# Attention and RWKV layer with paged decode and feed-forward, in fp32

A Trainium2 kernel in Tile, and a series of changes to it. Each change is traced through the code, then its result is given.

The kernel processes 512 prefill tokens and 8 decode tokens through RWKV heads, attention heads, gates and a feed-forward part. Dense products run on the PE as three products of high and low float32r parts, and the PSUM results of the input projections are evacuated with the `RSTD` scale. The list `PLAN['ORD']` names the segments: `prep`, `solve` and `scan` for the chunked RWKV recurrence, `attn` for prefill attention, and `K`, `snew`, `soft`, `V` for decode over cache pages. Working tiles share slots by tag (`T2R`, `T2A`, `Q4`) in the pool `wk`, and PSUM tiles of the pool `psp` share the tags `SR`, `SA`, `SB`, `SC` and `D`. Tile derives the semaphores from the tile accesses, hands slots of a tag out in code order, and lets other ready work be reordered by priority.

## The inputs

The reference program's inputs, by name, type and shape:

~~~text
x_prompt: float32 [1, 512, 1024]
x_sample: float32 [8, 1, 1024]
cache_k: float32 [1, 80, 128, 4, 128]
cache_v: float32 [1, 80, 128, 4, 128]
page_table: int32 [8, 8]
state_wkv: float32 [1, 8, 8, 64, 64]
state_shift: float32 [1, 8, 1792]
norm_mix: float32 [1, 1024]
w_in: float32 [1, 1024, 5376]
q_gain: float32 [1, 64]
k_gain: float32 [1, 64]
lambda_q1: float32 [1, 64]
lambda_k1: float32 [1, 64]
lambda_q2: float32 [1, 64]
lambda_k2: float32 [1, 64]
attn_out_gain: float32 [1, 128]
w_pa: float32 [1, 512, 1024]
shift_mu: float32 [1, 1792]
w0: float32 [1, 512]
w2: float32 [1, 64, 512]
a0: float32 [1, 512]
a2: float32 [1, 64, 512]
g2: float32 [1, 128, 512]
k_k: float32 [1, 512]
k_a: float32 [1, 512]
r_k: float32 [1, 8, 64]
gn_w: float32 [1, 512]
gn_b: float32 [1, 512]
w_pb: float32 [1, 512, 1024]
w_out: float32 [1, 1024, 1024]
norm_ffn: float32 [1, 1024]
w_gate: float32 [1, 1024, 2816]
w_up: float32 [1, 1024, 2816]
w_down: float32 [1, 2816, 1024]
~~~

## The kernel

This version passes the check below. Parts that the changes do not touch are left out, as marked.

~~~python
import math
from contextlib import ExitStack
import numpy as np
import concourse.bass as bass
import concourse.tile as tile
from concourse import mybir
F32 = mybir.dt.float32
F32R = mybir.dt.float32r
I32 = mybir.dt.int32
AF = mybir.ActivationFunctionType
ALU = mybir.AluOpType
AX = mybir.AxisListType
PSUM = bass.MemoryType.PSUM
DRAM = bass.MemoryType.DRAM
D = 1024
T = 520
TP = 512
NB = 8
HF = 260
WA, WB = 348, 176
WC = 2 * T - 2 * WA
H = 4
RH = 8
DFF = 2816
NF = DFF // 128
NPOOL = 80
NPG = 8
C = 32
SLOPE = [2.0 ** (-2 * (i + 1)) for i in range(H)]
CDEC = math.exp(-0.5)
NEG = -1.0e30
EPS = 1e-6
GN_EPS = 64e-5
LAM0 = 0.8 - 0.6 * math.exp(-0.3 * 0)
PV = {}
# ... lines 36 to 40 left out
NPV = _n
CC = {"eps": 0, "gneps": 1, "ln256": 2, "slope": 3, "nslope": 4, "c0": 5, "c1": 6}
NCC = 7
EPSV = {"eps": EPS, "gneps": GN_EPS}
def PI(p):
    return (p % 2) * 4 + p // 2
def host_consts():
# ... lines 48 to 66 left out
    sb[:, 1024:] = np.where(b[:, None] == np.arange(8)[None, :], 0.0, NEG)
    c["sbias"] = sb
    bh = b * 4 + h
    c["sel"] = (bh[:, None] == np.arange(32)[None, :]).astype(f)
    m = (np.arange(8)[:, None] == (np.arange(32) // 4)[None, :]).astype(f).reshape(1, 256)
    c["bmask"] = np.ascontiguousarray(np.broadcast_to(m, (128, 256)))
    pb, ph = (p % 32) // 4, p % 4
    sv = (pb[:, None, None] == np.arange(8)[None, None, :]) & (ph[:, None, None] == np.arange(4)[None, :, None])
    c["selv"] = sv.astype(f).reshape(128, 32)
    cc = np.zeros((128, NCC), f)
    cc[:, 0] = EPS
    cc[:, 1] = GN_EPS
    cc[:, 2] = 8 * math.log(2.0)
    hh = (p // 2) % 4
    cc[:, 3] = np.array(SLOPE)[hh]
    cc[:, 4] = -np.array(SLOPE)[hh]
    cc[:, 5] = (p % 2 == 0)
    cc[:, 6] = (p % 2 == 1)
    c["cc"] = cc
    return c
PLAN = {'ORD': ['lora', 'q', 'snq', 'prep0', 'prep1', 'prep2', 'prep3', 'svec', 'solve', 'srwkv', 'k', 'snew', 'K0', 'v', 'ak',
         'attn0', 'attn1', 'K1', 'K2', 'attn2', 'K3', 'K4', 'K5', 'K6', 'K7', 'soft', 'V0', 'V1', 'scan',
         'V2', 'attn3', 'V3', 'gate14', 'gate2', 'V4', 'V5', 'V6', 'V7', 'sout', 'gate3', 'gate0', 'gate4', 'gate5',
         'gate6', 'gate7', 'gate9', 'gate10', 'gate8', 'gate1', 'gate13', 'gate11', 'gate12', 'gate15', 'fin',
         'rout'],
 'FIRST': 'RRCB',
 'PRE': 1,
 'PR': {'lora': 3298,
        'snq': 2076,
        'solve': 1848,
        'srwkv': 1570,
        'ak': 3233,
        'snew': 1650,
        'V0': 616,
        'V1': 626,
        'V2': 636,
        'V3': 646,
        'V4': 656,
        'V5': 666,
        'V6': 676,
        'V7': 686,
        'sout': 1276,
        'gate0': 782,
        'gate6': 23,
        'gate7': 3309,
        'gate9': 3154,
        'gate1': 3621,
        'gate13': 2732,
        'fin': 619,
        'rout': 2429},
 'W': {'gate0': 'p',
       'gate1': 'p',
       'gate10': 'p',
       'gate11': 'p',
       'gate12': 'p',
       'gate13': 'p',
       'gate14': 'p',
       'gate15': 'p',
       'gate2': 'p',
       'gate3': 'p',
       'gate4': 'p',
       'gate5': 'p',
       'gate6': 'p',
       'gate7': 'p',
       'gate8': 'p',
       'gate9': 'p',
       'k': 'd',
       'lora': 'd',
       'prep0': 'p',
       'prep1': 'p',
       'prep2': 'p',
       'prep3': 'p',
       'q': 'p',
       'v': 'p',
       'pab': 'd'}}
BUFS = {'Q4': 4,
 'T2R': 13,
 'T2A': 16,
 'T2D': 2,
 'raw': 2,
 'w': 2,
 'D': 2,
 'pc': 2,
 'SR': 2,
 'SA': 2,
 'SB': 1,
 'SC': 1}
def body(ctx, tc, A):
    nc = tc.nc
    act, dve, pool, pe, sp = nc.scalar, nc.vector, nc.gpsimd, nc.tensor, nc.sync
    cst = ctx.enter_context(tc.tile_pool(name="cst", bufs=1))
    wp = ctx.enter_context(tc.tile_pool(name="wp", bufs=2))
    xp = ctx.enter_context(tc.tile_pool(name="xp", bufs=1))
    dp = ctx.enter_context(tc.tile_pool(name="dp", bufs=1, space=DRAM))
    p1 = ExitStack()
    psp = p1.enter_context(tc.tile_pool(name="psp", bufs=1, space=PSUM))
    c1 = p1.enter_context(tc.tile_pool(name="c1", bufs=1))
    wk = p1.enter_context(tc.tile_pool(name="wk", bufs=1))
    wload_eng = [dve]
    def Q4(st, name):
        return wk.tile([128, 1040], F32, tag="Q4", bufs=BUFS["Q4"], name=name)
    def T2(st, name, dt=F32):
        return wk.tile([128, T], dt, tag="T2" + st, bufs=BUFS["T2" + st], name=name)
    def SM(st, name, shape, bufs=2):
        return wk.tile(list(shape), F32, tag="sm" + st + name, bufs=bufs, name=name)
    def PS(st):
        return psp.tile([128, 512], F32, tag="S" + st, bufs=BUFS["S" + st], name="ps" + st)
    def PS32(st):
        return PS(st)[:, :32].rearrange("p (h b) -> p h b", h=4)
    def dram(name, shape):
        return dp.tile(shape, F32, name=name)
    gd = dram("gd", [128, 32, 32])
    bkd = dram("bkd", [8, 128, 512])
    vtd = dram("vtd", [512, 512])
    wrd = dram("wrd", [8, 128, 4, 128])
    bvd = dram("bvd", [128, 4, 520])
    td = dram("td", [128, 32, 32])
# ... lines 184 to 188 left out
    def load(pool_, name, rows=128):
        a = A[name]
        t = pool_.tile([rows] + list(a.shape[1:]), F32, name="c_" + name)
        sp.dma_start(out=t, in_=a)
        return t
    def tload(st, name, rows=128):
        t = T2(st, "c_" + name)[0:rows, :TP]
        sp.dma_start(out=t, in_=A[name])
        return t
    with tc.high_priority():
        PVT = load(cst, "pv")
        CCT = load(cst, "cc")
        ONES = load(cst, "ones")
    RSTD = cst.tile([128, T], F32, name="RSTD")
    def pv(name, i=0, w=1):
        a = PV[name][0] + i
        return PVT[:, a:a + w]
    def cc(name):
        return CCT[:, CC[name]:CC[name] + 1]
    def bc(ap, n):
        return ap.unsqueeze(2).to_broadcast([ap.shape[0], ap.shape[1], n])
    def wload(src, ncol):
        eng = wload_eng[0]
        with tc.high_priority():
            raw = wp.tile([128, 1024], F32, tag="raw", bufs=BUFS["raw"], name="raw")
            sp.dma_start(out=raw[:, :ncol], in_=src)
            r = []
            for o in range(0, ncol, 512):
                n = min(512, ncol - o)
                hi = wp.tile([128, 512], F32R, tag="whi", bufs=BUFS["w"], name="whi")
                act.copy(out=hi[:, :n], in_=raw[:, o:o + n])
                lo = wp.tile([128, 512], F32R, tag="wlo", bufs=BUFS["w"], name="wlo")
                eng.tensor_tensor(out=lo[:, :n], in0=raw[:, o:o + n], in1=hi.bitcast(F32)[:, :n], op=ALU.subtract)
                r += [(hi[:, i:i + 128], lo[:, i:i + 128]) for i in range(0, n, 128)]
        return r
    HALF = [slice(0, HF), slice(HF, T)]
    def dense_half(ps, wts, xhl, c, first=True, last=True):
        n = len(wts)
        for k in range(n):
            whi, wlo = wts[k]
            xhi, xlo = xhl[k]
            for j, (w, x) in enumerate(((whi, xhi), (whi, xlo), (wlo, xhi))):
                pe.matmul(out=ps, lhsT=w, rhs=x[:, c], start=(first and k == 0 and j == 0),
                          stop=(last and k == n - 1 and j == 2))
    first = list(PLAN["FIRST"])
    def PD():
        if first:
            return PS(first.pop(0))[:, :HF]
        return psp.tile([128, 512], F32, tag="D", bufs=BUFS["D"], name="psD")[:, :HF]
    def dense(wts, xhl, evac):
        for c in HALF:
            ps = PD()
            dense_half(ps, wts, xhl, c)
            with tc.high_priority():
                evac(ps, c)
    def split(src, hi, lo, scale=None):
        if scale is None:
            act.copy(out=hi, in_=src)
            dve.tensor_tensor(out=lo, in0=src, in1=hi.bitcast(F32), op=ALU.subtract)
        else:
            act.activation(out=hi, in_=src, func=AF.Copy, scale=scale)
            dve.scalar_tensor_tensor(out=lo, in0=src, scalar=scale, in1=hi.bitcast(F32), op0=ALU.mult, op1=ALU.subtract)
    tb = {"cur": None, "used": []}
    def lut(**kw):
        with tc.issue_after(tb["cur"].ins):
            i = act.activation(**kw)
        tb["used"].append(i)
        return i
    def table(name):
        with ExitStack() as es:
            for i in tb["used"]:
                es.enter_context(tc.issue_after(i.ins))
            tb["cur"] = act.preload_act_table_set(name)
        tb["used"] = []
    LNEXP, SIGM = "natural_log_exp_and_others", "sigmoid_and_others"
# ... lines 264 to 276 left out
    def scaled(name, w, f):
        t = cst.tile([128, w], F32, name="sc_" + name)
        dve.tensor_scalar(out=t, in0=pv(name, 0, w), scalar1=f, scalar2=None, op0=ALU.mult)
        return t
    X = xp.tile([128, 8, 2 * T], F32R, tag="X", name="X")
    XHI, XLO = X[:, :, :T], X[:, :, T:]
    xhl = [(XHI[:, k, :], XLO[:, k, :]) for k in range(8)]
    early = {}
    def x_stage():
# ... lines 286 to 289 left out
        for k in range(8):
            xt = T2("R", "xt")
            with tc.high_priority():
                sp.dma_start(out=xt, in_=A["xT"][:, k, :])
            if k == PLAN["PRE"]:
                early[24] = wload(A["w_in"][24], 1024)
            split(xt, XHI[:, k, :], XLO[:, k, :], gm[:, k:k + 1])
            sq = xa if k == 0 else T2("A", "xsq")
            act.activation(out=sq, in_=xt, func=AF.Square)
# ... lines 299 to 305 left out
    BLK = load(c1, "blk")
    IDENT = load(c1, "ident")
    SHS = load(c1, "shs")
    TRI = load(c1, "tri")
    MASKG = load(c1, "maskg")
    W2A = tload("R", "w2a", 65)
    A2 = tload("R", "a2p")
    OMU = c1.tile([128, 14], F32, name="OMU")
    dve.tensor_scalar(out=OMU, in0=pv("mu", 0, 14), scalar1=-1.0, scalar2=1.0, op0=ALU.mult, op1=ALU.add)
    OKA = c1.tile([128, 4], F32, name="OKA")
    dve.tensor_scalar(out=OKA, in0=pv("k_a", 0, 4), scalar1=-1.0, scalar2=1.0, op0=ALU.mult, op1=ALU.add)
    def proj(n, dst):
        def evac(ps, c):
            dve.tensor_tensor(out=dst[:, c], in0=ps, in1=RSTD[:, c], op=ALU.mult)
        dense(early.pop(n, None) or wload(A["w_in"][n], 1024), xhl, evac)
    def rw_tile(j, dst):
        pc = wk.tile([128, T + 8], F32, tag="pc", bufs=BUFS["pc"], name="pc")
        pool.memset(pc[:, 0:1], 0.0)
        proj(12 + j, pc[:, 1:T + 1])
        act.dma_start(out=A["o_shift"][:, j, :], in_=pc[:, TP:T + 1])
        tm = T2("D", "mixt")
        act.activation(out=tm, in_=pc[:, 1:T + 1], func=AF.Copy, scale=OMU[:, j:j + 1])
        dve.scalar_tensor_tensor(out=dst[:, :TP], in0=pc[:, 0:TP], scalar=pv("mu", j), in1=tm[:, :TP], op0=ALU.mult, op1=ALU.add)
        dve.scalar_tensor_tensor(out=dst[:, TP:], in0=SHS[:, j, :], scalar=pv("mu", j), in1=tm[:, TP:], op0=ALU.mult, op1=ALU.add)
    SGX = c1.tile([128, T], F32, name="SGX")
    sg, aT = [], []
    aS = SM("R", "aS", [128, 4, NB], 1)
    def lora():
        table(SIGM)
        m24 = T2("R", "m24")
# ... lines 336 to 364 left out
    DT = c1.tile([128, 16, 4], F32, name="DT")
    G = c1.tile([128, 8, 8, 64], F32, name="G")
    AT = c1.tile([128, 4, 512], F32, name="AT")
    TT = c1.tile([128, 4, 8, 32], F32, name="TT")
    KRV = c1.tile([128, 3, 4, NB], F32, name="KRV")
    KK2 = scaled("k_k", 4, -0.5)
    def prep(hp):
        tiles = []
        for i, j in enumerate((4, 0, 8)):
            t = T2("R", "krv"[i] + "T")
            rw_tile(j + hp, t)
            pool.tensor_copy(out=KRV[:, i, hp, :], in_=t[:, TP:])
            tiles.append(t[:, :TP])
            yield
        kv, rv, vv = tiles
        e12, e3 = [], T2("R", "e3")[:, :TP]
        for q in range(2):
# ... lines 382 to 388 left out
            e = e.rearrange("p (c i t) -> p c i t", i=2, t=C)
            act.copy(out=DT[:, 8 * q:8 * q + 8, hp], in_=e[:, :, 1, C - 1])
            e12.append(e)
        inv, nt = T2("R", "kinv")[:, :TP], T2("R", "knt")[:, :TP]
# ... lines 393 to 408 left out
            def ch(x):
                return x[:, q * 256:(q + 1) * 256].rearrange("p (c t) -> p c t", t=C)
# ... lines 411 to 418 left out
        for h2 in range(2):
            r0, h = 64 * h2, 2 * hp + h2
            ps = PS("R").rearrange("p (a c) -> p a c", a=8)
            for p in range(8):
                for e in range(2):
                    c = slice(64 * e, 64 * e + 64)
                    pe.matmul(out=ps[c, PI(p), :], lhsT=bkp[p // 4][r0:r0 + 64, p % 4, c], rhs=arp[p // 4][r0:r0 + 64, p % 4, c],
                              start=True, stop=True)
            dve.tensor_tensor(out=G[:, h], in0=ps, in1=MASKG.unsqueeze(1).to_broadcast([128, 8, 64]), op=ALU.mult)
# ... lines 428 to 431 left out
        for q in range(2):
            pool.tensor_tensor(out=bks[q], in0=bks[q], in1=bc(DT[:, 8 * q:8 * q + 8, hp], 64), op=ALU.mult)
            act.dma_start(out=wrd[4 * q:4 * q + 4, :, hp, :].rearrange("a p c -> p a c"), in_=arp[q])
            act.copy(out=ac[:, q * 256:(q + 1) * 256].rearrange("p (c t) -> p c t", t=C), in_=ars[q][:, :, 0, :])
        ps = PS("R")
        for g in range(4):
            pe.transpose(out=ps[:, g * 128:(g + 1) * 128], in_=ac[:, g * 128:(g + 1) * 128], identity=IDENT)
        act.copy(out=AT[:, :, hp * 128:(hp + 1) * 128], in_=ps.rearrange("p (g c) -> p g c", g=4))
        for q in range(2):
            ps = PS("R")
            for i in range(4):
                pe.transpose(out=ps[:, i * 128:(i + 1) * 128], in_=bkp[q][:, i, :], identity=IDENT)
            t = T2("R", "bst")[:, :TP]
            act.copy(out=t, in_=ps)
            act.dma_start(out=bkd[4 * q:4 * q + 4, :, hp * 128:(hp + 1) * 128].rearrange("a p c -> p a c"),
                          in_=t.rearrange("p (a c) -> p a c", a=4))
# ... lines 448 to 450 left out
        t = T2("R", "vst")[:, :TP]
        act.copy(out=t, in_=ps)
        act.dma_start(out=vtd[:, hp * 128:(hp + 1) * 128].rearrange("(a p) c -> p a c", p=128), in_=t.rearrange("p (a c) -> p a c", a=4))
        dve.scalar_tensor_tensor(out=kp, in0=rv, scalar=pv("r_k", hp), in1=kp, op0=ALU.mult, op1=ALU.mult)
# ... lines 455 to 458 left out
    SV = c1.tile([128, 5, 64], F32, name="SV")
    SVV = c1.tile([128, 32], F32, name="SVV")
    def sample_vec():
        kS, rS, vS = KRV[:, 0], KRV[:, 1], KRV[:, 2]
        vec = SM("R", "vec", [128, 4, 5, NB], 1)
        def s32(name):
            return SM("R", name, [128, 4, NB], 1)
# ... lines 466 to 478 left out
        dve.tensor_tensor(out=vec[:, :, 2, :], in0=kks, in1=kS, op=ALU.mult)
        pool.tensor_copy(out=vec[:, :, 3, :], in_=rS)
        pool.tensor_copy(out=vec[:, :, 4, :], in_=vS)
        dve.tensor_tensor(out=ksq, in0=rS, in1=bc(pv("r_k", 0, 4), NB), op=ALU.mult)
        dve.tensor_tensor(out=ksq, in0=ksq, in1=vec[:, :, 2, :], op=ALU.mult)
# ... lines 484 to 486 left out
        dve.tensor_tensor(out=bvs, in0=ps, in1=vS, op=ALU.mult)
        act.dma_start(out=bvd[:, :, TP:], in_=bvs)
        ps = PS("R")
        for hp in range(4):
            pe.transpose(out=ps[0:40, hp * 128:(hp + 1) * 128], in_=vec[:, hp, :, :], identity=IDENT)
        svt = T2("R", "svt")
        act.copy(out=svt[0:40, :TP], in_=ps[0:40, :])
        act.dma_start(out=sd, in_=svt[0:40, :TP])
        sdv = sd.rearrange("(v b) (h j) -> (b h) v j", b=8, j=64)
        sdi = sd.rearrange("(v b) (h i j) -> v i (b h) j", b=8, i=2, j=32)
        for i in range(2):
            act.dma_start(out=SV[64 * i:64 * i + 64, 0:4, :], in_=sdv[:, 0:4, :])
            act.dma_start(out=SV[64 * i:64 * i + 64, 4, :], in_=wd.rearrange("b (h j) -> (b h) j", j=64))
            act.dma_start(out=SVV[64 * i:64 * i + 64, :], in_=sdi[4, i])
    STB = [c1.tile([128, 4, 64], F32, name=f"STB{i}") for i in range(2)]
    WZ = [c1.tile([128, 2, 4, 2, 2, 32], F32, name=f"WZ{i}") for i in range(2)]
    for t in WZ:
        for i in range(2):
            pool.memset(t[64 * (1 - i):64 * (1 - i) + 64, i], 0.0)
    def solve():
        au = Q4("R", "au")[:, :1024].rearrange("p (s t) -> p s t", t=C)
        act.dma_start(out=au, in_=gd)
        rr = Q4("R", "rr")[:, :1024]
        pool.memset(rr, 0.0)
        pool.memset(rr[:, 0:1024:33], 1.0)
        rr = rr.rearrange("p (s t) -> p s t", t=C)
        tmpr = Q4("R", "tmpr")
        for s in range(C - 1):
            n, m = s + 1, C - 1 - s
            tv = tmpr[:, :n * m].rearrange("p (a b) -> p a b", b=m)
            dve.tensor_tensor(out=tv, in0=rr[:, 0:n, s:s + 1].to_broadcast([128, n, m]),
                              in1=au[:, s:s + 1, s + 1:C].to_broadcast([128, n, m]), op=ALU.mult)
            dve.tensor_tensor(out=rr[:, 0:n, s + 1:C], in0=rr[:, 0:n, s + 1:C], in1=tv, op=ALU.add)
        act.dma_start(out=td, in_=rr)
        for e in range(2):
            for pp in range(2):
                r0 = 32 * (2 * pp + e)
                u0 = 64 * e + 32 * pp
                act.dma_start(out=TT[r0:r0 + 32].rearrange("s g h t -> s (g h) t"), in_=td[u0:u0 + 32].rearrange("u s t -> s u t"))
    YBN = []
    GNW = scaled("gn_w", 4, -1.0 / 128)
    def gnorm(y, rows, c0):
# ... lines 529 to 533 left out
        sq = wk.tile([128, TP], F32, tag="gsq", bufs=1, name="gsq")[0:rows]
# ... lines 535 to 546 left out
    def sample_rwkv():
        sa, ysr = SM("R", "sa", [128, 32], 1), SM("R", "ysr", [128, 32], 1)
        def vb(i):
            return SV[:, i:i + 1, :].to_broadcast([128, 8, 64])
        for q in range(4):
            c = slice(8 * q, 8 * q + 8)
            S = T2("R", "S")[:, :TP].rearrange("p (i j) -> p i j", j=64)
            tmp = T2("R", "Stmp")[:, :TP].rearrange("p (i j) -> p i j", j=64)
            act.dma_start(out=S, in_=A["wkv"][:, c, :])
            pool.tensor_tensor(out=tmp, in0=S, in1=vb(0), op=ALU.mult)
            dve.tensor_reduce(out=sa[:, c], in_=tmp, axis=AX.X, op=ALU.add)
            pool.tensor_tensor(out=S, in0=S, in1=vb(4), op=ALU.mult)
            pool.tensor_tensor(out=tmp, in0=bc(sa[:, c], 64), in1=vb(1), op=ALU.mult)
            pool.tensor_tensor(out=S, in0=S, in1=tmp, op=ALU.add)
            pool.tensor_tensor(out=tmp, in0=bc(SVV[:, c], 64), in1=vb(2), op=ALU.mult)
            pool.tensor_tensor(out=S, in0=S, in1=tmp, op=ALU.add)
            act.dma_start(out=A["o_wkvs"][:, c, :], in_=S)
            pool.tensor_tensor(out=tmp, in0=S, in1=vb(3), op=ALU.mult)
            dve.tensor_reduce(out=ysr[:, c], in_=tmp, axis=AX.X, op=ALU.add)
        act.dma_start(out=yd, in_=ysr)
        ys = wk.tile([128, TP], F32, tag="yg", bufs=2, name="ys")
# ... lines 568 to 570 left out
        gnorm(ys, 8, TP)
    st = {}
    def scan_ak(g):
        uvs = []
        ps = PS("R")
        for pp in range(2):
# ... lines 577 to 579 left out
            for e in range(2):
                k = slice(64 * e + 32, 64 * e + 64)
                act.dma_start(out=uv[k, :TP], in_=vtd[p * 64 + e * 32:p * 64 + e * 32 + 32, :])
            for h in range(8):
                for e in range(2):
                    k, o = slice(64 * e + 32, 64 * e + 64), 32 * (2 * pp + e)
                    pe.matmul(out=ps[o:o + 32, h * 64:h * 64 + 64], lhsT=G[k, h, PI(p), 0:32], rhs=uv[k, h * 64:h * 64 + 64],
                              start=True, stop=True)
        ak = T2("R", "ak")[:, :TP]
        act.copy(out=ak, in_=ps)
        return ak, uvs
    def scan_u0(g, ak):
        ps = PS("R")
        for h in range(8):
            for cc4 in range(4):
                k = slice(32 * cc4, 32 * cc4 + 32)
                pe.matmul(out=ps[k, h * 64:h * 64 + 64], lhsT=TT[k, g, h, :], rhs=ak[k, h * 64:h * 64 + 64], start=True, stop=True)
        u0 = T2("R", "u0")[:, :TP]
        act.copy(out=u0, in_=ps)
        return u0
    def scan_w(p):
        g, pp = p // 2, p % 2
        bt = T2("R", "bt")
        act.dma_start(out=bt[:, :TP], in_=bkd[p])
        wr = WZ[p % 2]
        for i in range(2):
            q = slice(64 * i, 64 * i + 64)
            act.dma_start(out=wr[q, i].rearrange("p h e i t -> p h (e i t)"), in_=wrd[p, q])
        for e in range(2):
            k = slice(32 * (2 * pp + e), 32 * (2 * pp + e) + 32)
            ps = PS("R")[:, :128].rearrange("p (h x) -> p h x", h=4)
            for h in range(8):
                o = 64 * (h % 2)
                pe.matmul(out=ps[o:o + 64, h // 2, :], lhsT=AT[k, g, h * 64:h * 64 + 64], rhs=TT[k, g, h, :], start=True, stop=True)
            for i in range(2):
                q = slice(64 * i, 64 * i + 64)
                act.copy(out=wr[q, i, :, e, 0, :], in_=ps[q])
        return bt, wr
    def scan_chain(p, bt, wr, uv, u0):
        pp = p % 2
        b0 = 64 * pp
        if pp == 0:
            st["y"] = wk.tile([128, TP], F32, tag="yg", bufs=2, name="yg")
        yg = st["y"]
        for e in range(2):
            c = 2 * p + e
            r0, w0 = 64 * e, 32 * (2 * pp + e)
            if c > 0:
                old = st["S"]
                sc = PS("C")
                for h in range(8):
                    pe.matmul(out=sc[r0:r0 + 64, h * 64:h * 64 + 64], lhsT=wr[:, h % 2, h // 2, e, :, :], rhs=old[:, h // 2, :],
                              start=True, stop=True)
                dve.tensor_tensor(out=uv[r0:r0 + 32, :TP], in0=sc[r0:r0 + 32, :], in1=u0[w0:w0 + 32, :], op=ALU.add)
                act.copy(out=yg[b0 + 32 * e:b0 + 32 * e + 32, :TP], in_=sc[r0 + 32:r0 + 64, :])
            else:
                dve.tensor_copy(out=uv[r0:r0 + 32, :TP], in_=u0[w0:w0 + 32, :])
                pool.memset(yg[0:32, :], 0.0)
            ps = PS("C")[:, :256].rearrange("p (h x) -> p h x", h=4)
            for h in range(8):
                j0 = 64 * (h % 2)
                pe.matmul(out=ps[j0:j0 + 64, h // 2, :], lhsT=bt[r0:r0 + 64, h * 64:h * 64 + 64],
                          rhs=uv[r0:r0 + 64, h * 64:h * 64 + 64], start=True, stop=True)
            new = STB[c % 2]
            if c > 0:
                dve.tensor_tensor(out=new, in0=ps, in1=st["SD"], op=ALU.add)
            else:
                dve.tensor_copy(out=new, in_=ps)
            st["S"] = new
            if c < 15:
                SD = SM("R", "SD", [128, 4, 64])
                dve.tensor_tensor(out=SD, in0=new, in1=bc(DT[:, c + 1, :], 64), op=ALU.mult)
                st["SD"] = SD
    def scan_post(p, uv):
        g, b0 = p // 2, 64 * (p % 2)
        yg = st["y"]
        ps = PS("R")
        for h in range(8):
            for e in range(2):
                k, o = slice(64 * e, 64 * e + 64), b0 + 32 * e
                pe.matmul(out=ps[o:o + 32, h * 64:h * 64 + 64], lhsT=G[k, h, PI(p), 32:64], rhs=uv[k, h * 64:h * 64 + 64],
                          start=True, stop=True)
# ... lines 662 to 665 left out
        if p == 7:
            act.dma_start(out=A["o_wkvp"], in_=st["S"])
    qT, kA = [], []
    QS = c1.tile([128, 4, NB], F32, name="QS")
    KS = c1.tile([128, 4, NB], F32, name="KS")
    def qk_proj(lst, n0, h, gain, xs, nm):
        x = T2("A", nm)
        lst.append(x)
        proj(n0 + h, x)
        pool.tensor_copy(out=xs[:, h, :], in_=x[:, TP:])
        y, t = T2("A", "qsq")[:, :TP], T2("A", "qnt")[:, :TP]
        act.activation(out=t, in_=x[:, :TP], func=AF.Square)
        ps = PS("A")
        pe.matmul(out=ps, lhsT=BLK, rhs=t, start=True, stop=True)
        rsq(y, t, ps, 64.0, "eps")
        dve.scalar_tensor_tensor(out=x[:, :TP], in0=x[:, :TP], scalar=gain(h), in1=y, op0=ALU.mult, op1=ALU.mult)
    def qk_norm_s(x, gain):
        y, t = SM("A", "s32", [128, 4, NB]), SM("A", "t32", [128, 4, NB])
        act.activation(out=t, in_=x, func=AF.Square)
        ps = PS32("A")
        pe.matmul(out=ps, lhsT=BLK, rhs=t, start=True, stop=True)
        rsq(y, t, ps, 64.0, "eps")
        for h in range(4):
            dve.scalar_tensor_tensor(out=x[:, h, :], in0=x[:, h, :], scalar=gain(h), in1=y[:, h, :], op0=ALU.mult, op1=ALU.mult)
    GQ = c1.tile([128, 4], F32, name="GQ")
    for h in range(4):
        act.mul(out=GQ[:, h:h + 1], in_=pv("q_gain"), mul=-0.125 / SLOPE[h] / 128)
    GK = scaled("k_gain", 1, -1.0 / 128)
    def gq(h):
        return GQ[:, h:h + 1]
    def gk(h):
        return GK
    CF = c1.tile([128, 2], F32, name="CF")
    CFS = c1.tile([128, 1], F32, name="CFS")
    GO = c1.tile([128, 1], F32, name="GO")
    def lam():
        LV = T2("A", "lamv")[:, :256].rearrange("p (a b c) -> p a b c", a=2, b=2)
# ... lines 703 to 713 left out
    OHI, OLO = [], []
    def onorm(src, hi, lo, sq, t, ps):
        act.activation(out=t, in_=src, func=AF.Square)
        pe.matmul(out=ps, lhsT=ONES, rhs=t, start=True, stop=True)
        rsq(sq, t, ps, 128.0, "eps")
        dve.scalar_tensor_tensor(out=sq, in0=src, scalar=GO, in1=sq, op0=ALU.mult, op1=ALU.mult)
        split(sq, hi, lo)
    def v_proj(h):
        vh = T2("A", "vh")
        proj(8 + h, vh)
        act.dma_start(out=A["o_v"][:, h, :], in_=vh)
        ps = PS("A")
        for kb in range(4):
            pe.transpose(out=ps[:, kb * 128:(kb + 1) * 128], in_=vh[:, kb * 128:(kb + 1) * 128], identity=IDENT)
        VT.append(T2("A", "VT")[:, :TP])
        act.copy(out=VT[h], in_=ps)
        ps = PS("A")
        pe.transpose(out=ps[0:8, 0:128], in_=vh[:, TP:], identity=IDENT)
        act.copy(out=vs[:, h * 128:(h + 1) * 128], in_=ps[0:8, 0:128])
    def attn(h):
        ot = T2("A", "ot")[:, :TP]
        for qt in range(4):
# ... lines 736 to 739 left out
            for c in range(2):
# ... lines 741 to 743 left out
                e = T2("A", "es")
                dve.tensor_tensor_reduce(out=e[:, :n], in0=ps[:, :n], in1=st["abase"][:, 512 - n:512], scale=1.0, scalar=-3.0e38,
                                         op0=ALU.add, op1=ALU.max, accum_out=mx[:, c:c + 1])
                es.append(e)
# ... lines 748 to 757 left out
            for kb in range(qt + 1):
                pe.transpose(out=ps[:, kb * 128:(kb + 1) * 128], in_=es[0][:, kb * 128:(kb + 1) * 128], identity=IDENT)
            act.copy(out=es[1][:, :n], in_=ps[:, :n])
            ps = PS("A")
            for kb in range(qt + 1):
                pe.matmul(out=ps[:, :128], lhsT=VT[h][:, kb * 128:(kb + 1) * 128], rhs=es[1][:, kb * 128:(kb + 1) * 128],
                          start=(kb == 0), stop=(kb == qt))
            act.copy(out=ot[:, qt * 128:(qt + 1) * 128], in_=ps[:, :128])
            yield
        OHI.append(T2("A", "OHI", F32R))
        OLO.append(T2("A", "OLO", F32R))
        onorm(ot, OHI[h][:, :TP], OLO[h][:, :TP], T2("A", "osq")[:, :TP], T2("A", "ont")[:, :TP], PS("A"))
    QBF = c1.tile([128, 1056], F32, name="QB")
    pool.memset(QBF, 0.0)
    QB = QBF[:, :1024].rearrange("p (b h m) -> p b h m", b=8, h=4)
    PTAB = c1.tile([1, 64], I32, name="PTAB")
    act.dma_start(out=PTAB, in_=A["page_table"])
    def page(i):
        return nc.values_load(PTAB[0:1, i:i + 1], engines={mybir.EngineType.SP}, min_val=0, max_val=NPOOL - 1,
                              skip_runtime_bounds_check_because="the page table holds page numbers of the pool")
    def load_pages(src, b, pg, nm):
        t = Q4("B", nm)[:, :1024].rearrange("p (a c) -> p a c", a=2)
        for i in range(2):
            v = page(b * 8 + pg + i)
            sp.dma_start(out=t[:, i, :], in_=src[bass.ds(v, 1)].rearrange("o p c -> (o p) c"))
        return t
    def sample_q():
        for g in range(2):
            d = QBF[:, 512 * g:512 * g + 544].rearrange("p (b h x) -> p b h x", b=4, h=4)
            for c in range(2):
                r = slice(64 * c, 64 * c + 64)
                dve.tensor_copy(out=d[r, :, :, c], in_=QS[r, :, 4 * g:4 * g + 4].rearrange("p h b -> p b h"))
    BORD = [0, 4, 1, 5, 2, 6, 3, 7]
    def sample_k(n):
        if n % 4 == 0:
            st["sk"] = PS("B")
        ps, o = st["sk"], 256 * (n // 2 % 2)
        for b in BORD[4 * (n % 2):4 * (n % 2) + 4]:
            kt = load_pages(A["cache_k"], b, 2 * (n // 2), "kt").rearrange("p a (h t) -> p a h t", h=4)
            r = 32 * (b // 4)
            for h in range(4):
                pe.matmul(out=ps[r:r + 32, o:o + 256].rearrange("p (a t) -> p a t", a=2), lhsT=QB[:, b, h, :], rhs=kt[:, :, h, :],
                          start=(b % 4 == 0 and h == 0), stop=(b % 4 == 3 and h == 3))
        if n % 4 == 3:
            sample_row(n // 4, ps, 512)
    def sample_row(i, ps, n):
        c = slice(512 * i, 512 * i + n)
        dve.tensor_tensor_reduce(out=st["ss"][:, c], in0=ps[0:64, :n], in1=st["sbias"][:, c], scale=1.0, scalar=-3.0e38,
                                 op0=ALU.add, op1=ALU.max, accum_out=st["m3"][:, i:i + 1])
    def sample_rows():
        t = wk.tile([128, 1032], F32, tag="ss", name="ss")
        st["ss"], st["sbias"] = t[0:64], t[64:128]
        act.dma_start(out=st["sbias"], in_=A["sbias"])
        st["m3"] = SM("A", "m3", [64, 4], 1)
    def sample_new():
        ps = PS("B")
        for b in BORD:
            r = 32 * (b // 4)
            for h in range(4):
                pe.matmul(out=ps[r:r + 32, 0:8], lhsT=QB[:, b, h, :], rhs=KS[:, h, :],
                          start=(b % 4 == 0 and h == 0), stop=(b % 4 == 3 and h == 3))
        sample_row(2, ps, 8)
    def sample_soft():
        SEL = load(c1, "sel", 64)
        BMASK = load(c1, "bmask")
        ss, m3 = st["ss"], st["m3"]
        dve.tensor_reduce(out=m3[:, 3:4], in_=m3[:, 0:3], axis=AX.X, op=ALU.max)
        nbs = SM("A", "nbs", [64, 2], 1)
        dve.tensor_tensor(out=nbs[:, 0:1], in0=m3[:, 3:4], in1=cc("nslope")[0:64], op=ALU.mult)
        lut(out=ss, in_=ss, func=AF.Exp, scale=cc("slope")[0:64], bias=nbs[:, 0:1], accum_out=nbs[:, 1:2])
        dve.reciprocal(out=nbs[:, 1:2], in_=nbs[:, 1:2])
        dve.tensor_tensor(out=nbs[:, 1:2], in0=nbs[:, 1:2], in1=CFS[0:64], op=ALU.mult)
        dve.tensor_scalar(out=ss, in0=ss, scalar1=nbs[:, 1:2], scalar2=None, op0=ALU.mult)
        ps = PS("B")
        for pg in range(8):
            pe.matmul(out=ps[:, pg * 32:(pg + 1) * 32], lhsT=ss[:, pg * 128:(pg + 1) * 128], rhs=SEL, start=True, stop=True)
        pe.matmul(out=ps[0:8, 256:288], lhsT=ss[:, 1024:1032], rhs=SEL, start=True, stop=True)
        ptm = []
        for pg in range(8):
# ... lines 837 to 844 left out
    def sample_v(b, O, ptm):
        for pg in range(0, 8, 2):
            vt = load_pages(A["cache_v"], b, pg, "vt")
            for i in range(2):
                q = 32 * ((pg + i) % 4)
                pe.matmul(out=O[q:q + 32, :], lhsT=ptm[pg + i][:, b, :], rhs=vt[:, i, :],
                          start=(b == 0 and pg < 4), stop=(b == 7 and pg >= 4 and q > 0))
            yield
    def sample_out(O, pn, vs):
        SELV = load(c1, "selv")
        pe.matmul(out=O[0:32, :], lhsT=pn, rhs=vs, start=False, stop=True)
        os_ = T2("A", "os")[:, :TP]
        act.copy(out=os_, in_=O)
        ps = PS32("B")
        for h in range(4):
            pe.matmul(out=ps[:, h, :], lhsT=os_[:, h * 128:(h + 1) * 128], rhs=SELV[:, h * 8:(h + 1) * 8], start=True, stop=True)
        oS = SM("A", "oS", [128, 4, NB], 1)
        act.copy(out=oS, in_=ps)
        return oS
    def attn_final(oS):
        y, t = SM("A", "s32", [128, 4, NB]), SM("A", "t32", [128, 4, NB])
        act.activation(out=t, in_=oS, func=AF.Square)
        ps = PS32("B")
        pe.matmul(out=ps, lhsT=ONES, rhs=t, start=True, stop=True)
        rsq(y, t, ps, 128.0, "eps")
        dve.scalar_tensor_tensor(out=y, in0=oS, scalar=GO, in1=y, op0=ALU.mult, op1=ALU.mult)
        for h in range(4):
            split(y[:, h, :], OHI[h][:, TP:], OLO[h][:, TP:])
    YHI, YLO = [], []
    def rwkv_out():
# ... lines 875 to 877 left out
        for hp in range(4):
            pe.matmul(out=ps[:, hp, :], lhsT=G2[:, hp * 128:(hp + 1) * 128], rhs=SGX[:, TP:], start=True, stop=True)
        act.copy(out=gps, in_=ps)
        for hp in range(4):
            bv = T2("R", "bvl")
# ... lines 883 to 889 left out
            dve.tensor_tensor(out=bv[:, TP:], in0=bv[:, TP:], in1=gps[:, hp, :], op=ALU.mult)
            split(bv, YHI[hp], YLO[hp])
    def gates(n):
        gt = wk.tile([128, T + 8], F32, tag="pc", bufs=BUFS["pc"], name="gt")[:, :T]
        dense(wload(A["w_in"][26 + n], 1024), xhl, lambda ps, c: dve.tensor_tensor(out=gt[:, c], in0=ps, in1=RSTD[:, c], op=ALU.mult))
        act.dma_start(out=gad[n], in_=gt)
    def run(gen):
        for _ in gen or ():
            pass
    lst = {}
    def seg_lora():
        lora()
    def seg_prep(hp):
        run(prep(hp))
    def seg_svec():
        sample_vec()
    def seg_solve():
        solve()
        for hp in range(4):
            YBN.append(T2("R", "YBN"))
    def seg_srwkv():
        sample_rwkv()
    def seg_ak():
        lst["ak"] = scan_ak(0)
    def seg_scan():
        ak, uvs = lst["ak"]
        nxt = scan_w(0), scan_u0(0, ak), uvs
        for p in range(8):
            g, pp = p // 2, p % 2
            (bt, wr), u0, uvs = nxt
            if p < 7:
                w = scan_w(p + 1)
                if pp == 1:
                    ak, uvs2 = scan_ak(g + 1)
                    nxt = w, scan_u0(g + 1, ak), uvs2
                else:
                    nxt = w, u0, uvs
            with tc.high_priority():
                scan_chain(p, bt, wr, uvs[pp], u0)
            scan_post(p, uvs[pp])
    def seg_q():
        for h in range(4):
            qk_proj(qT, 0, h, gq, QS, "qT")
        qk_norm_s(QS, gq)
    def seg_k():
        for h in range(4):
            qk_proj(kA, 4, h, gk, KS, "kA")
            act.dma_start(out=A["o_k"][:, h, :TP], in_=kA[h][:, :TP])
        qk_norm_s(KS, gk)
        act.dma_start(out=A["o_k"][:, :, TP:], in_=KS)
    VT = []
    vs = c1.tile([8, 512], F32, name="vs")
    def seg_snq():
        sample_q()
        sample_rows()
    def seg_snew():
        sample_new()
    def seg_v():
        for h in range(4):
            v_proj(h)
        lam()
        st["abase"] = load(c1, "abase")
    def seg_K(b):
        sample_k(b)
    def seg_attn(h):
        run(attn(h))
    def seg_soft():
        lst["ptm"], lst["pn"] = sample_soft()
        lst["O"] = PS("B")
    def seg_V(b):
        run(sample_v(b, lst["O"], lst["ptm"]))
    def seg_sout():
        lst["oS"] = sample_out(lst["O"], lst["pn"], vs)
    def seg_fin():
        attn_final(lst["oS"])
    def seg_rout():
        rwkv_out()
    def seg_gate(n):
        gates(n)
# ... lines 969 to 980 left out
    M = xp.tile([128, 8, 2 * T], F32R, tag="X", name="M")
# ... lines 982 to 991 left out
        def evg(gg):
            def evac(ps, c):
                dve.tensor_tensor(out=gg[:, c], in0=ps, in1=gg[:, c], op=ALU.mult)
            return evac
# ... lines 996 to 1001 left out
    pf = ctx.enter_context(tc.tile_pool(name="pf", bufs=1, space=PSUM))
    p2 = ctx.enter_context(tc.tile_pool(name="p2", bufs=1))
    fp = ctx.enter_context(tc.tile_pool(name="fp", bufs=6))
    def FT(name):
        return fp.tile([128, T], F32, tag="F", name=name)
    F = p2.tile([128, 8, 2 * T], F32R, name="F")
    HH = p2.tile([128, NF, 2 * T], F32R, name="HH")
    acc = p2.tile([128, T], F32, name="acc")
    gf = scaled("norm_ffn", 8, -0.5 / D)
    def PW():
        return pf.tile([128, 3, 512], F32, tag="W", bufs=2, name="psW")
    def dense3(ps, wts, x, k0=0, nk=8):
        for k, (whi, wlo) in enumerate(wts, k0):
            s, e = k == 0, k == nk - 1
            xk = x[:, k, :]
            pe.matmul(out=ps[:, 0, :WA], lhsT=whi, rhs=xk[:, 0:WA], start=s, stop=False)
            pe.matmul(out=ps[:, 1, :WA], lhsT=whi, rhs=xk[:, WA:2 * WA], start=s, stop=e)
            pe.matmul(out=ps[:, 2, :WC], lhsT=whi, rhs=xk[:, 2 * WA:], start=s, stop=False)
            pe.matmul(out=ps[:, 0, :HF], lhsT=wlo, rhs=xk[:, 0:HF], start=False, stop=e)
            pe.matmul(out=ps[:, 2, HF - WB:WC], lhsT=wlo, rhs=xk[:, HF:T], start=False, stop=e)
    WH = [(slice(0, WA), 0, slice(0, WA)), (slice(WA, T), 1, slice(0, T - WA))]
    WL = [(slice(0, WB), 1, slice(T - WA, WA)), (slice(WB, T), 2, slice(0, WC))]
    def add(ps, dst, parts):
        for c, i, w in parts:
            dve.tensor_tensor(out=dst[:, c], in0=ps[:, i, w], in1=dst[:, c], op=ALU.add)
# ... lines 1027 to 1040 left out
    for c in HALF:
        ps = pf.tile([128, 512], F32, tag="N", bufs=2, name="psN")[:, :HF]
# ... lines 1043 to 1047 left out
        def column(w, dst):
            ps = PW()
            dense3(ps, wload(w[n], 1024), F)
            with tc.high_priority():
                for c, i, w in WL:
                    act.copy(out=dst[:, c], in_=ps[:, i, w])
                add(ps, dst, WH)
                dve.tensor_tensor(out=dst, in0=dst, in1=RSTD, op=ALU.mult)
# ... lines 1056 to 1074 left out
    def cm(a, n):
        return f(a).reshape(n, 128).T
    def wt(w, kt):
        k, n = w.shape
        return w.reshape(kt, 128, n // 128, 128).transpose(2, 1, 0, 3).reshape(n // 128, 128, kt * 128)
# ... lines 1080 to 1103 left out
OUTS = {"o_y": (128, 8, T), "o_k": (128, 4, T), "o_v": (128, 4, T), "o_wkvp": (128, 4, 64), "o_shift": (128, 14, 9),
        "o_wkvs": (128, 32, 64)}
def host_outputs(r):
    y = r["o_y"].transpose(2, 1, 0).reshape(T, D)
    def kv(a):
        a = a.transpose(2, 1, 0)
        return a[:TP].reshape(1, 1, TP, H, 128).copy(), a[TP:].reshape(1, NB, 1, H, 128).copy()
    kp, ks = kv(r["o_k"])
    vp, vs = kv(r["o_v"])
    wp = r["o_wkvp"].reshape(2, 64, 4, 64).transpose(2, 0, 3, 1).reshape(1, 1, RH, 64, 64).copy()
    sh = r["o_shift"].transpose(2, 1, 0).reshape(9, 1792)
    ws = r["o_wkvs"].reshape(2, NB, RH, 32, 64).transpose(1, 2, 0, 3, 4).reshape(1, NB, RH, 64, 64).copy()
    return (y[:TP].reshape(1, TP, D).copy(), y[TP:].reshape(NB, 1, D).copy(), kp, vp, wp, sh[0].reshape(1, 1, 1792).copy(),
            ks, vs, ws, sh[1:].reshape(1, NB, 1792).copy())
def kernel(**inputs):
# ... lines 1119 to 1122 left out
    A = {n: nc.dram_tensor(n, a.shape, mybir.dt.from_np(a.dtype), kind="ExternalInput").ap() for n, a in arrays.items()}
    for n, s in OUTS.items():
        A[n] = nc.dram_tensor(n, s, F32, kind="ExternalOutput").ap()
# ... lines 1126 to 1131 left out
~~~

## The check

Each version is built for the chip and then run in the instruction-level simulator with its race detector on. The run must end, and the outputs must be finite and agree with the reference within bounds. A version can fail by a data race (a PSUM bank conflict among them), a semaphore race, a deadlock, NaN or inf, wrong values, a read of memory that it has not written, or a refusal by the build. The simulator fills memory that was never written with NaN and refuses most reads of bytes that still belong to an earlier tile. Tile gives a tile its slot at its first write; tiles of one tag take their slots in the order in which the code first writes them, while other ready work may be reordered; a deadlock over slots is found when the kernel is built.

## Change 1, to the kernel above

~~~diff
--- before.py
+++ after.py
@@ -84,8 +84,8 @@
     cc[:, 6] = (p % 2 == 1)
     c["cc"] = cc
     return c
-PLAN = {'ORD': ['lora', 'q', 'snq', 'prep0', 'prep1', 'prep2', 'prep3', 'svec', 'solve', 'srwkv', 'k', 'snew', 'K0', 'v', 'ak',
-         'attn0', 'attn1', 'K1', 'K2', 'attn2', 'K3', 'K4', 'K5', 'K6', 'K7', 'soft', 'V0', 'V1', 'scan',
+PLAN = {'ORD': ['lora', 'q', 'snq', 'prep0', 'prep1', 'prep2', 'prep3', 'svec', 'solve', 'srwkv', 'k', 'K0', 'v', 'ak',
+         'attn0', 'attn1', 'K1', 'K2', 'attn2', 'K3', 'K4', 'K5', 'K6', 'K7', 'snew', 'soft', 'V0', 'V1', 'scan',
          'V2', 'attn3', 'V3', 'gate14', 'gate2', 'V4', 'V5', 'V6', 'V7', 'sout', 'gate3', 'gate0', 'gate4', 'gate5',
          'gate6', 'gate7', 'gate9', 'gate10', 'gate8', 'gate1', 'gate13', 'gate11', 'gate12', 'gate15', 'fin',
          'rout'],
~~~

This change moves the `snew` segment in `PLAN['ORD']` from just before `K0` to just after `K7`, leaving its `PR` entry as it was. Two things are to be checked: whether the single `PS("B")` slot passes from `st["sk"]` through `sample_new` to `sample_soft` without a circular wait, and whether `ss[:, 1024:1032]` and `m3[:, 2:3]` are written before `sample_soft` reads them.

`BUFS` gives `'SB': 1`. In the new order `sample_k(0)` takes that slot as `st["sk"]`, and `sample_row` in `K3` is its last reader. `sample_k(4)` takes it next and `sample_row` in `K7` ends it. Then `sample_new` asks for `PS("B")`, and `sample_row(2, ps, 8)` reads it before `sample_soft` asks.

The `K` segments need `QB`, page tiles and the tiles that `sample_rows` sets up, nothing of `sample_new`. `sample_new` needs `QB` and `KS`, and `KS` is finished in `k`, ahead of `K0`. The entry `'snew': 1650` can move ready work, but first writes of one tag keep code order. Each holder ends without a later holder's tile, so no circle forms.

With `i = 2`, `c = slice(512 * i, 512 * i + n)` is 1024:1032, and `accum_out` is `m3[:, 2:3]`. `K3` and `K7` write the other 1024 columns and `m3` columns 0 and 1. In `sample_soft` the reduce over `m3[:, 0:3]` and the `lut` over `ss` follow in code, so Tile makes both wait for all three writes.

Verdict: it passes the check.

Result: the version passed the check.

## Change 2, to the kernel above

~~~diff
--- before.py
+++ after.py
@@ -601,19 +601,15 @@
         g, pp = p // 2, p % 2
         bt = T2("R", "bt")
         act.dma_start(out=bt[:, :TP], in_=bkd[p])
-        wr = WZ[p % 2]
-        for i in range(2):
-            q = slice(64 * i, 64 * i + 64)
-            act.dma_start(out=wr[q, i].rearrange("p h e i t -> p h (e i t)"), in_=wrd[p, q])
+        wr = T2("R", "wr")[:, :TP].rearrange("p (h e i t) -> p h e i t", h=4, e=2, i=2)
+        act.dma_start(out=wr.rearrange("p h e i t -> p h (e i t)"), in_=wrd[p])
         for e in range(2):
             k = slice(32 * (2 * pp + e), 32 * (2 * pp + e) + 32)
             ps = PS("R")[:, :128].rearrange("p (h x) -> p h x", h=4)
             for h in range(8):
                 o = 64 * (h % 2)
                 pe.matmul(out=ps[o:o + 64, h // 2, :], lhsT=AT[k, g, h * 64:h * 64 + 64], rhs=TT[k, g, h, :], start=True, stop=True)
-            for i in range(2):
-                q = slice(64 * i, 64 * i + 64)
-                act.copy(out=wr[q, i, :, e, 0, :], in_=ps[q])
+            act.copy(out=wr[:, :, e, 0, :], in_=ps)
         return bt, wr
     def scan_chain(p, bt, wr, uv, u0):
         pp = p % 2
@@ -628,8 +624,9 @@
                 old = st["S"]
                 sc = PS("C")
                 for h in range(8):
-                    pe.matmul(out=sc[r0:r0 + 64, h * 64:h * 64 + 64], lhsT=wr[:, h % 2, h // 2, e, :, :], rhs=old[:, h // 2, :],
-                              start=True, stop=True)
+                    j0 = 64 * (h % 2)
+                    pe.matmul(out=sc[r0:r0 + 64, h * 64:h * 64 + 64], lhsT=wr[j0:j0 + 64, h // 2, e, :, :],
+                              rhs=old[j0:j0 + 64, h // 2, :], start=True, stop=True)
                 dve.tensor_tensor(out=uv[r0:r0 + 32, :TP], in0=sc[r0:r0 + 32, :], in1=u0[w0:w0 + 32, :], op=ALU.add)
                 act.copy(out=yg[b0 + 32 * e:b0 + 32 * e + 32, :TP], in_=sc[r0 + 32:r0 + 64, :])
             else:
~~~

This change loads `wr` into a `T2R` tile and contracts each head in `scan_chain` over its own 64 partitions, leaving the `WZ` tiles allocated and their memsets in place. Two things are to be checked: whether the 13 `T2R` slots cover every tile live in `seg_scan` once `wr` is counted, and whether even-head and odd-head matmuls, on different row halves, never write one bank and quadrant of `sc` at once.

`scan_chain` draws its tiles from `yg`, `PS("C")` and `SD`, none of them a `T2R` slot. `seg_scan` emits `scan_w(p + 1)`, which now takes two `T2R` slots for `bt` and `wr`, ahead of chain `p`. That chain reads `bt`, `wr`, `uv` and `u0`, all first written earlier. It can therefore finish with 13 slots and give back its `bt` and `wr`, so the first place holds.

`sc = PS("C")` is `[128, 512]` in F32, which is 2 KiB per partition, one bank. The first step with `c > 0` is `p = 0`, `e = 1`, where `r0` is 64. Head 0 contracts rows 0:64 into `sc[64:128, 0:64]`. Head 1 contracts rows 64:128 into `sc[64:128, 64:128]`. The columns differ, but the bank and both quadrants are the same.

The two stand on different row tiles, which the PE starts about 4 ns apart and runs together, so queue order does not separate them. The Trainium skill, "PSUM — Partial Sum Buffer", says such writes into one bank and quadrant collide, with an error from 4 fp32 columns up. Here each writes 64.

Verdict: it fails with a data race.

Result: the version failed with a data race.

~~~text
PsumBankConflict: PSUM bank conflict (core 0): PE WRITE(psC_4014) and the earlier PE WRITE(psC_4014) both use PSUM bank 4, partitions 64-95, and nothing orders them: the earlier instruction is PE instruction #2099 and engine PE is only synchronized with PE instructions through #2091. PSUM collision: two Tensor Engine matmuls from different row tiles (stationary operands at SBUF partitions 0 and 64, tiling mode 64x64) write the same PSUM bank quadrant (partitions 64-127 and 64-127) without ordering. The PE array runs different row tiles of one tiling mode concurrently; on trn2 this is NRT error 1004 (PSUM_COLLISION) at 4 or more fp32 columns per matmul and silently wrong sums at 1-2 columns. Order the two with a semaphore wait, or put them on different banks. (neuron-cc's scheduler fences such pairs, in a pass concourse does not run; Tile serializes the accesses to each PSUM bank.)
[cut]
~~~

## Change 3, to the kernel above

~~~diff
--- before.py
+++ after.py
@@ -499,10 +499,6 @@
             act.dma_start(out=SV[64 * i:64 * i + 64, 4, :], in_=wd.rearrange("b (h j) -> (b h) j", j=64))
             act.dma_start(out=SVV[64 * i:64 * i + 64, :], in_=sdi[4, i])
     STB = [c1.tile([128, 4, 64], F32, name=f"STB{i}") for i in range(2)]
-    WZ = [c1.tile([128, 2, 4, 2, 2, 32], F32, name=f"WZ{i}") for i in range(2)]
-    for t in WZ:
-        for i in range(2):
-            pool.memset(t[64 * (1 - i):64 * (1 - i) + 64, i], 0.0)
     def solve():
         au = Q4("R", "au")[:, :1024].rearrange("p (s t) -> p s t", t=C)
         act.dma_start(out=au, in_=gd)
@@ -601,19 +597,15 @@
         g, pp = p // 2, p % 2
         bt = T2("R", "bt")
         act.dma_start(out=bt[:, :TP], in_=bkd[p])
-        wr = WZ[p % 2]
-        for i in range(2):
-            q = slice(64 * i, 64 * i + 64)
-            act.dma_start(out=wr[q, i].rearrange("p h e i t -> p h (e i t)"), in_=wrd[p, q])
+        wr = T2("R", "wr")[:, :TP].rearrange("p (h e i t) -> p h e i t", h=4, e=2, i=2)
+        act.dma_start(out=wr.rearrange("p h e i t -> p h (e i t)"), in_=wrd[p])
         for e in range(2):
             k = slice(32 * (2 * pp + e), 32 * (2 * pp + e) + 32)
             ps = PS("R")[:, :128].rearrange("p (h x) -> p h x", h=4)
             for h in range(8):
                 o = 64 * (h % 2)
                 pe.matmul(out=ps[o:o + 64, h // 2, :], lhsT=AT[k, g, h * 64:h * 64 + 64], rhs=TT[k, g, h, :], start=True, stop=True)
-            for i in range(2):
-                q = slice(64 * i, 64 * i + 64)
-                act.copy(out=wr[q, i, :, e, 0, :], in_=ps[q])
+            act.copy(out=wr[:, :, e, 0, :], in_=ps)
         return bt, wr
     def scan_chain(p, bt, wr, uv, u0):
         pp = p % 2
@@ -628,8 +620,9 @@
                 old = st["S"]
                 sc = PS("C")
                 for h in range(8):
-                    pe.matmul(out=sc[r0:r0 + 64, h * 64:h * 64 + 64], lhsT=wr[:, h % 2, h // 2, e, :, :], rhs=old[:, h // 2, :],
-                              start=True, stop=True)
+                    j0 = 64 * (h % 2)
+                    pe.matmul(out=sc[r0:r0 + 64, h * 64:h * 64 + 64], lhsT=wr[j0:j0 + 64, h // 2, e, :, :],
+                              rhs=old[j0:j0 + 64, h // 2, :], start=True, stop=True)
                 dve.tensor_tensor(out=uv[r0:r0 + 32, :TP], in0=sc[r0:r0 + 32, :], in1=u0[w0:w0 + 32, :], op=ALU.add)
                 act.copy(out=yg[b0 + 32 * e:b0 + 32 * e + 32, :TP], in_=sc[r0 + 32:r0 + 64, :])
             else:
~~~

This change removes the `WZ` tiles and their memsets, loads `wr` into a `T2R` tile, and contracts each head in `scan_chain` over 64 partitions. Two things are to be checked: whether even-head and odd-head matmuls, on different row halves, never write one bank and quadrant of `sc` at once, and whether the 13 `T2R` slots cover every tile live in `seg_scan` once `wr` is counted.

In `scan_chain` the new `j0 = 64 * (h % 2)` alternates 0, 64, 0, 64 over the eight heads. Both operands, `wr[j0:j0 + 64, h // 2, e, :, :]` and `old[j0:j0 + 64, h // 2, :]`, start at that row, while the output rows `r0:r0 + 64` are the same for every head. `sc` is one tile of 512 fp32 per partition, a single 2 KiB bank.

The branch is first taken at `c = 1`, with `r0 = 64`. Head 0 then writes partitions 64–127, columns 0:64, from row tile 0. Head 1 writes partitions 64–127, columns 64:128, from row tile 64. The Trainium skill, "PSUM — Partial Sum Buffer", names this a collision by bank and quadrant, not by address, an error at 4 or more fp32 columns per matmul. It is a race between two PE writes.

The slots do not decide. `scan_chain` takes no `T2R` tile, and its `bt`, `wr`, `uv` and `u0` are first written earlier, so it frees its pair for the next `scan_w`.

Verdict: it fails with a data race.

Result: the version failed with a data race.

~~~text
PsumBankConflict: PSUM bank conflict (core 0): PE WRITE(psC_4008) and the earlier PE WRITE(psC_4008) both use PSUM bank 4, partitions 64-95, and nothing orders them: the earlier instruction is PE instruction #2122 and engine PE is only synchronized with PE instructions through #2114. PSUM collision: two Tensor Engine matmuls from different row tiles (stationary operands at SBUF partitions 0 and 64, tiling mode 64x64) write the same PSUM bank quadrant (partitions 64-127 and 64-127) without ordering. The PE array runs different row tiles of one tiling mode concurrently; on trn2 this is NRT error 1004 (PSUM_COLLISION) at 4 or more fp32 columns per matmul and silently wrong sums at 1-2 columns. Order the two with a semaphore wait, or put them on different banks. (neuron-cc's scheduler fences such pairs, in a pass concourse does not run; Tile serializes the accesses to each PSUM bank.)
[cut]
~~~

## Change 4, to the kernel above

This one passes the check and is taken as given; later changes start from it.

~~~diff
--- before.py
+++ after.py
@@ -139,6 +139,12 @@
        'q': 'p',
        'v': 'p',
        'pab': 'd'}}
+DEPS = [('lora', 'prep0'), ('prep0', 'prep1'), ('prep1', 'prep2'), ('prep2', 'prep3'), ('prep3', 'svec'), ('prep3', 'solve'),
+        ('svec', 'srwkv'), ('solve', 'srwkv'), ('solve', 'ak'), ('ak', 'scan'), ('solve', 'scan'), ('q', 'snq'), ('snq', 'K0'), ('k', 'snew'), ('K7', 'snew'),
+        ('q', 'attn0'), ('k', 'attn0'), ('v', 'attn0'), ('attn0', 'attn1'), ('attn1', 'attn2'), ('attn2', 'attn3'),
+        ('K0', 'K1'), ('K1', 'K2'), ('K2', 'K3'), ('K3', 'K4'), ('K4', 'K5'), ('K5', 'K6'), ('K6', 'K7'), ('K7', 'soft'),
+        ('snew', 'soft'), ('v', 'soft'), ('soft', 'V0'), ('V0', 'V1'), ('V1', 'V2'), ('V2', 'V3'), ('V3', 'V4'), ('V4', 'V5'),
+        ('V5', 'V6'), ('V6', 'V7'), ('V7', 'sout'), ('sout', 'fin'), ('attn3', 'fin'), ('scan', 'rout'), ('srwkv', 'rout')]
 BUFS = {'Q4': 4,
  'T2R': 13,
  'T2A': 16,
~~~

## Change 5, on top of change 4

~~~diff
--- before.py
+++ after.py
@@ -84,8 +84,8 @@
     cc[:, 6] = (p % 2 == 1)
     c["cc"] = cc
     return c
-PLAN = {'ORD': ['lora', 'q', 'snq', 'prep0', 'prep1', 'prep2', 'prep3', 'svec', 'solve', 'srwkv', 'k', 'snew', 'K0', 'v', 'ak',
-         'attn0', 'attn1', 'K1', 'K2', 'attn2', 'K3', 'K4', 'K5', 'K6', 'K7', 'soft', 'V0', 'V1', 'scan',
+PLAN = {'ORD': ['lora', 'q', 'snq', 'prep0', 'prep1', 'prep2', 'prep3', 'svec', 'solve', 'srwkv', 'k', 'K0', 'v', 'ak',
+         'attn0', 'attn1', 'K1', 'K2', 'attn2', 'K3', 'K4', 'K5', 'K6', 'K7', 'snew', 'soft', 'V0', 'V1', 'scan',
          'V2', 'attn3', 'V3', 'gate14', 'gate2', 'V4', 'V5', 'V6', 'V7', 'sout', 'gate3', 'gate0', 'gate4', 'gate5',
          'gate6', 'gate7', 'gate9', 'gate10', 'gate8', 'gate1', 'gate13', 'gate11', 'gate12', 'gate15', 'fin',
          'rout'],
~~~

With `DEPS` already in the file, this change moves `snew` in `PLAN['ORD']` from before `K0` to between `K7` and `soft`. Two things are to be checked: whether `ss[:, 1024:1032]` and `m3[:, 2:3]` are complete before `sample_soft` reads them, and whether the one `PS("B")` slot is released by `K7`'s `sample_row` before `sample_new` needs it, whatever priority `PR` gives `snew`.

`sample_row(i, ps, n)` writes `ss` columns `slice(512 * i, 512 * i + n)` and, by `accum_out`, `m3` column `i`. The new order calls it with `i = 0` in `K3`, `i = 1` in `K7` and `i = 2`, `n = 8` in `snew`: 512 + 512 + 8 = 1032 columns and three maxima. `sample_soft` stands after all three. Its reduce reads `m3[:, 0:3]` and its `lut` reads the whole of `ss`, and Tile turns both into waits on the earlier DVE writes.

The tag `SB` has one buffer. `sample_k(4)` opens the tile that `K4` to `K7` fill, and the branch `if n % 4 == 3:` runs its only reader, `sample_row`, in `K7`. That read needs `ps`, `sbias`, `ss` and `m3`, none of which waits for `sample_new`, so the slot comes free.

`sample_new` then writes rows 0:32 and 32:64, with `start` true at `b = 0` and `b = 4`, so each quadrant begins afresh. Its other inputs, `QB` and `KS`, come from `snq` and `k`. A priority of 1650 cannot move its first write ahead of `K4`'s, because one tag keeps code order.

Verdict: it passes the check.

Result: the version passed the check.
